# A change to a kernel

A Trainium2 kernel in raw Bass. Each change is traced through the code before it is run; then its result is given, and at the end why.

## The inputs

From the reference program:

~~~python
D_MODEL = 1024
BATCH = 1
SEQ = 256
DEPTH = 2
A_HEADS = 4
A_DK = 128
A_DV = 128
A_KD = A_HEADS * A_DK
A_WIDTH = A_HEADS * A_DV
A_CHUNK = 64
B_Q_HEADS = 8
B_KV_HEADS = 2
B_HEAD_DIM = 64
B_WIDTH = B_Q_HEADS * B_HEAD_DIM
B_KV_WIDTH = B_KV_HEADS * B_HEAD_DIM
WINDOW = 128
ROPE_DIM = B_HEAD_DIM // 4
ROPE_THETA = 500000.0
AB_IN_WIDTH = 2 * A_KD + 2 * A_WIDTH + B_WIDTH + 2 * B_KV_WIDTH
AB_OUT_WIDTH = A_WIDTH + B_WIDTH
POOL_WINDOWS = (2, 4, 8, 16)
POOL_GROUPS = 4
POOL_GROUP = D_MODEL // POOL_GROUPS
D_FF = 2816
CONV_WIDTH = 3
N_EVEN = (DEPTH + 1) // 2
N_ODD = DEPTH // 2
ALPHA = (2.0 * DEPTH) ** 0.25
BETA = (8.0 * DEPTH) ** -0.25
LN_EPS = 1e-5
RMS_EPS = 1e-6
F32 = jnp.float32
GRID_W = 64
CTX_LEN = 256
H_M = 4
DH_M = 128
M_W = H_M * DH_M
H_A = 8
H_KV = 2
DH_A = 64
A_Q = H_A * DH_A
A_KV = H_KV * DH_A
GQA_GROUP = H_A // H_KV
WIN_BLOCK = 128
ROPE_THETA_2 = 10000.0
AB_WIDTHS = (M_W, M_W, M_W, M_W, 4 * H_M, A_Q, A_KV, A_KV)
MIX_W = M_W + A_Q
H_C = 4
def setup_inputs(seed=0):
    out = dict(first_inputs(seed))
    for name, value in second_inputs(seed + 1).items():
        if name != "x":
            out[name + "_2"] = value
    return out
def setup_inputs(seed=0):
    import zlib
    import numpy as np
    out = dict(_drawn_inputs(seed))
    spreads = {}
    factors = {'ada_b': 2.78,
     'hgrn_norm_g': 8.0,
     'attn_sinks': 8.0,
     'pool_scale': 8.0,
     'ffn_conv_b': 8.0,
     'b_mod_2': 6.262,
     'ab_norm_w_2': 8.0,
     'ab_sink_2': 8.0,
     'gla_gate_up_2': 3.499,
     'gla_gate_b_2': 2.741,
     'gla_norm_w_2': 8.0,
     'peer_wq_2': 7.605,
     'peer_keys_2': 7.685,
     'peer_u_2': 8.0,
     'peer_v_2': 7.586}
    for name, (base, spread) in spreads.items():
        noise = np.random.default_rng([zlib.crc32(name.encode()), seed]).standard_normal(out[name].shape)
        drawn = base * np.exp(spread * noise) if base else spread * noise
        out[name] = __import__('jax').numpy.asarray(drawn.astype(out[name].dtype))
    for name, factor in factors.items():
        out[name] = (out[name] * factor).astype(out[name].dtype)
    return out
~~~

## The kernel

This version passes the check below. Parts that the changes do not touch are left out, as marked.

~~~python
from contextlib import ExitStack
import numpy as np
import concourse.bass as bass
from concourse import mybir
from concourse.alu_op_type import AluOpType as ALU
ACT = mybir.ActivationFunctionType
AX = mybir.AxisListType
F32 = mybir.dt.float32
I32 = mybir.dt.int32
U32 = mybir.dt.uint32
BF16 = mybir.dt.bfloat16
F32R = mybir.dt.float32r
# ... lines 13 to 21 left out
A_HEADS, A_DIM, GQA = 8, 64, 4
# ... lines 23 to 79 left out
def load(nc, name, pairs):
    with Stage(nc, name) as st:
        s_loaded = st.sem("loaded")
        with nc.Block() as block:
            @block.sync
            def _(sp):
                for dst, src in pairs:
                    sp.dma_start(dst, src).then_inc(s_loaded, 16)
                sp.wait_ge(s_loaded, 16 * len(pairs))
def products(nc, out, lhs, rhs, start, stop):
    for n, (a, b) in enumerate(((lhs[0], rhs[0]), (lhs[0], rhs[1]), (lhs[1], rhs[0]))):
# ... lines 91 to 94 left out
def split(nc, name, src, pair, ahead):
    with Stage(nc, name) as st:
        s_hi = st.sem("hi")
        chunks = src.shape[1]
        with nc.Block() as block:
# ... lines 100 to 103 left out
            def _(act):
                for k in range(chunks):
                    nc.scalar.activation(pair[0][:, k], src[:, k], ACT.Copy).then_inc(s_hi, 1)
            @block.vector
            def _(dve):
                for k in range(chunks):
                    dve.wait_ge(s_hi, k + 1)
                    nc.vector.tensor_tensor(pair[1][:, k], src[:, k], pair[0][:, k].bitcast(F32), ALU.subtract)
class Ahead:
# ... lines 113 to 118 left out
    def fetch(self, sp, m, bank, s_lo):
        for i in range(self.pieces):
# ... lines 121 to 123 left out
            src = self.weights[bass.ds(m, 1), :, i * self.width:(i + 1) * self.width].rearrange("a p c -> p (a c)")
            sp.dma_start(self.raw[:, slot, :], src).then_inc(self.s_loaded[slot], 16)
# ... lines 126 to 128 left out
def project(nc, name, weights, kc, rhs, t, segments, loads=(), into=None, host=None, quota=()):
    with Stage(nc, name) as st:
# ... lines 131 to 140 left out
        with nc.Block() as block:
            @block.sync
            def _(sp):
# ... lines 144 to 147 left out
                for dst, src in loads:
                    sp.dma_start(dst, src).then_inc(s_extra, 16)
# ... lines 150 to 235 left out
def token_major(nc, name, weights, n, xt, t, dst):
    with Stage(nc, name) as st:
# ... lines 238 to 245 left out
        with nc.Block() as block:
# ... lines 247 to 259 left out
            def _(pe):
                for k in range(KD):
                    pe.wait_ge(s_lo, k + 1)
                    for i in range(tiles):
                        for g, (a, b) in enumerate(groups):
# ... lines 265 to 268 left out
            def _(act):
# ... lines 270 to 275 left out
                for i in range(tiles):
                    for g, (a, b) in enumerate(groups):
                        nc.scalar.activation(dst[:, i, a:b], acc[:, i * len(groups) + g, 0:b - a], ACT.Copy)
def modulate(nc, name, h, pair, x, mods, shift, cols, ahead=None):
    with Stage(nc, name) as st:
        s_h, s_hi = st.sem("h"), st.sem("hi")
        n = len(cols)
        with nc.Block() as block:
# ... lines 284 to 288 left out
            def _(dve):
                for k in range(KD):
                    for i, c in enumerate(cols):
# ... lines 292 to 306 left out
def layer_norm(nc, name, x, sq, gain, bias, mean_of_d, then=None, hosted=None):
    with Stage(nc, name) as st:
# ... lines 309 to 321 left out
        with nc.Block() as block:
# ... lines 323 to 338 left out
            def _(dve):
                step = Steps(dve, s_step)
                def fold():
# ... lines 342 to 344 left out
                    for i, c in enumerate(then.cols):
# ... lines 346 to 679 left out
                @block.vector
                def _(dve):
                    nc.vector.memset(ubuf[:], 0.0).then_inc(s_zero, 1)
                    dve.sem_inc(s_tap, 6)
                    def lo(m, slot):
                        dve.wait_ge(s_hi, m + 1)
                        nc.vector.tensor_tensor(w[1][:, slot, :], raw[:, slot, :], w[0][:, slot, :].bitcast(F32),
                                                ALU.subtract).then_inc(s_lo, 1)
                    def hidden_lo(f):
                        dve.wait_ge(s_hidden_hi, f + 1)
                        nc.vector.tensor_tensor(hidden_pair[1][:, f, :], hidden[:, f % 2, :], hidden_pair[0][:, f, :].bitcast(F32),
                                                ALU.subtract).then_inc(s_hidden_lo, 1)
                    def body(f):
                        b = f % 2
                        dve.wait_ge(s_u, f + 1)
                        nc.vector.tensor_scalar(cbuf[:, b, :], ubuf[:, b, 0:T], conv[:, f:f + 1, 0],
                                                conv[:, f:f + 1, 3], ALU.mult, ALU.add).then_inc(s_tap, 1)
                        for j in (1, 2):
                            dve.wait_ge(s_tap, f * 3 + 6 + j)
                            nc.vector.scalar_tensor_tensor(cbuf[:, b, :], ubuf[:, b, j:j + T], conv[:, f:f + 1, j],
                                                           cbuf[:, b, :], ALU.mult, ALU.add).then_inc(s_tap, 1)
                        for m in (f * 2 + 4, f * 2 + 5):
                            if m < 2 * KF:
                                lo(m, m % 4)
                        if f >= 1:
                            hidden_lo(f - 1)
                        dve.wait_ge(s_silu, f + 1)
                        dve.wait_ge(s_summed, f * 2 + 6)
                        if f >= 2:
                            dve.wait_ge(s_hidden_lo, f - 1)
                        nc.vector.tensor_tensor(hidden[:, b, :], sbuf[:, b, :], acc[:, 2 * b + 1, 0:T], ALU.mult).then_inc(s_hidden, 1)
                        host.form(dve, up_quota[f])
                    for m in range(4):
                        lo(m, m)
                    for f in range(KF):
                        body(f)
                    hidden_lo(KF - 1)
        project(nc, name + "_down", down_ahead, KF, hidden_pair, T, (), into=(x, gate), host=host, quota=down_quota)
def decayed_scores(nc, name, q, k, directions, masks, at, off, ctx=None):
    with Stage(nc, name) as st:
        nd, last = len(directions), LEVELS + 1 + (ctx is not None)
        qd, kd = st.sb("qd", [P, 2, H, T]), st.sb("kd", [P, 2, H, T])
        near, far, exp_near, exp_far = (st.sb(n, [P, H, T]) for n in ("near", "far", "exp_near", "exp_far"))
        zeros = st.sb("zeros", [P, T])
        acc = st.ps("acc", [P, 2, H * NT, P])
        ctx_acc = st.ps("ctx_acc", [P, 2, H, T]) if ctx else None
        s_init, s_ready, s_scored, s_kept, s_exp, s_grown = (
            st.sem(n) for n in ("init", "ready", "scored", "kept", "exp", "grown"))
        plan = [(0, 0)] + [(d, level) for d in range(nd) for level in range(1, last + 1)]
        grown = lambda d, level: 2 * (d * last + level)
        kept = lambda n: sum(level <= LEVELS + 1 for _, level in plan[:n + 1])
        def halves(ap, size):
            return ap.rearrange("p h (b c s) -> p (h b) c s", c=2, s=size)
        def sides(d):
            return (0, 1) if directions[d][1] else (1, 0)
        with nc.Block() as block:
            @block.vector
            def _(dve):
                init = Steps(dve, s_init)
                init.done(nc.vector.memset(at, 0.0))
                init.done(nc.vector.memset(zeros[:], 0.0))
                init.done(nc.vector.memset(qd[:, 1], 0.0))
                init.link(nc.vector.memset(kd[:, 1], 0.0))
                nc.vector.tensor_scalar(qd[:, 0], q, float(nd), None, ALU.mult).then_inc(s_ready, 1)
                nc.vector.tensor_copy(kd[:, 0], k).then_inc(s_ready, 1)
                def keep(n):
                    d, level = plan[n]
                    if level > LEVELS + 1:
                        return
                    dve.wait_ge(s_scored, n + 1)
                    if level == LEVELS + 1:
                        ins = nc.vector.tensor_copy(off[d], acc[:, n % 2, 0:H, :])
                    else:
                        if n >= 1:
                            dve.wait_ge(s_kept, kept(n - 1))
                        ins = nc.vector.copy_predicated(at, over(masks[d][:, level, :], H * NT), acc[:, n % 2])
                    ins.then_inc(s_kept, 1)
                for n, (d, level) in enumerate(plan):
                    if n == 0:
                        continue
                    g, backwards = directions[d]
                    tc, sc = sides(d)
                    if level == 1:
                        nc.vector.tensor_copy(near[:], g).then_inc(s_grown, 1)
                        nc.vector.memset(far[:], 0.0).then_inc(s_grown, 1)
                        dve.wait_ge(s_grown, grown(d, 1))
                    b, size = n % 2, 2 ** (level - 1)
                    dve.wait_ge(s_exp, 2 * n)
                    if n >= 2:
                        dve.wait_ge(s_scored, n - 1)
                        dve.wait_ge(s_ready, 2 * n)
                    if level <= LEVELS + 1:
                        nc.vector.tensor_tensor(halves(qd[:, b], size)[:, :, tc], halves(q, size)[:, :, tc],
                                                halves(exp_near[:], size)[:, :, tc], ALU.mult).then_inc(s_ready, 1)
                        nc.vector.tensor_tensor(halves(kd[:, b], size)[:, :, sc], halves(k, size)[:, :, sc],
                                                halves(exp_far[:], size)[:, :, sc], ALU.mult).then_inc(s_ready, 1)
                    else:
                        nc.vector.tensor_tensor(qd[:, b], q, exp_near[:], ALU.mult).then_inc(s_ready, 1)
                        nc.vector.tensor_tensor(kd[:, b], ctx[0], exp_far[:], ALU.mult).then_inc(s_ready, 1)
                    if LEVELS < level < last:
                        cg = ctx[1][d]
                        init.link(nc.vector.memset(far[:], 0.0))
                        for h in range(H):
                            out, src = ((far[:, h, 1:T], cg[:, h, 0:T - 1]) if backwards else
                                        (far[:, h, T - 2::-1], cg[:, h, T - 1:0:-1]))
                            ins = nc.vector.tensor_tensor_scan(out, zeros[:, 0:T - 1], src, 0.0, ALU.add, ALU.add)
                        ins.then_inc(s_grown, 1)
                    keep(n - 1)
                keep(len(plan) - 1)
            @block.gpsimd
            def _(pool):
                for n, (d, level) in enumerate(plan):
                    if n == 0 or level == last:
                        continue
                    backwards = directions[d][1]
                    tc, sc = sides(d)
                    size = 2 ** (level - 1)
                    near_h, far_h = halves(near[:], size), halves(far[:], size)
# ... lines 798 to 807 stand in the diff
            def _(act):
                for n, (d, level) in enumerate(plan):
# ... lines 810 to 824 stand in the diff
                    for i in range(2):
                        nc.scalar.activation(ctx[2][:, i], ctx_acc[:, i], ACT.Copy)
            @block.tensor
            def _(pe):
                for n, (d, level) in enumerate(plan):
                    b = n % 2
                    pe.wait_ge(s_ready, 2 * n + 2)
                    if n >= 2:
                        pe.wait_ge(s_kept, kept(n - 2))
                    for h in range(H):
                        if level <= LEVELS:
                            for i in range(NT):
                                tile = slice(i * P, (i + 1) * P)
                                ins = nc.tensor.matmul(acc[:, b, h * NT + i, :], kd[:, b, h, tile], qd[:, b, h, tile],
                                                       start=True, stop=True)
                        elif level == LEVELS + 1:
                            tc, sc = sides(d)
                            ins = nc.tensor.matmul(acc[:, b, h, :], kd[:, b, h, sc * P:(sc + 1) * P],
                                                   qd[:, b, h, tc * P:(tc + 1) * P], start=True, stop=True)
                        else:
                            for i in range(2):
                                ins = nc.tensor.matmul(ctx_acc[:, i, h, :], kd[:, b, h, i * P:(i + 1) * P], qd[:, b, h, :],
                                                       start=(d == 0 and h % 2 == 0), stop=(d == nd - 1),
                                                       skip_group_check=True)
                    ins.then_inc(s_scored, 1)
def head_norm(nc, name, src, y, gate, weight, width, eps, ident, values=None):
    with Stage(nc, name) as st:
        tiles, chunks = y.shape[2] // P, y.shape[1]
        per_head = width // P
        o, sq = st.sb("o", [P, tiles, chunks, P]), st.sb("sq", [P, 2, per_head, P])
        stat = st.sb("stat", [P, tiles, H])
        turned = st.ps("turned", [P, chunks, tiles * P])
        if values:
            src = st.ps("values", [P, tiles, chunks, P])
        s_values, s_squared, s_step, s_root, s_scaled, s_turned = (
            st.sem(n) for n in ("values", "squared", "step", "root", "scaled", "turned"))
        in_bank = 512 // width
        with nc.Block() as block:
            @block.tensor
            def _(pe):
                if values:
                    for i in range(tiles):
                        for h in range(H):
                            terms = values(i, h)
                            for n, (score, value) in enumerate(terms):
                                ins = nc.tensor.matmul(src[:, i, h * per_head:(h + 1) * per_head, :].rearrange("p k c -> p (k c)"),
                                                       score, value, start=(n == 0), stop=(n == len(terms) - 1))
                            ins.then_inc(s_values, 1)
                for i in range(tiles):
                    pe.wait_ge(s_scaled, i + 1)
                    for c in range(chunks):
                        ins = nc.tensor.transpose(turned[:, c, i * P:(i + 1) * P], o[:, i, c, :], ident)
                    ins.then_inc(s_turned, 1)
            @block.scalar
            def _(act):
                for i in range(tiles):
                    for h in range(H):
                        n = i * H + h
                        if values:
                            act.wait_ge(s_values, (n // in_bank + 1) * in_bank)
                        if n >= 2:
                            act.wait_ge(s_squared, n - 1)
                        nc.scalar.activation(sq[:, n % 2], src[:, i, h * per_head:(h + 1) * per_head, :], ACT.Square,
                                             accum_out=stat[:, i, h:h + 1]).then_inc(s_squared, 1)
                act.wait_ge(s_step, 2)
                nc.scalar.activation(stat[:], stat[:], ACT.Sqrt).then_inc(s_root, 1)
            @block.vector
            def _(dve):
                step = Steps(dve, s_step)
                dve.wait_ge(s_squared, tiles * H)
                step.link(nc.vector.tensor_scalar(stat[:], stat[:], 1.0 / width, eps, ALU.mult, ALU.add))
                step.link(nc.vector.reciprocal(stat[:], stat[:]))
                dve.wait_ge(s_root, 1)
                for i in range(tiles):
                    nc.vector.tensor_tensor(o[:, i].rearrange("p (h k) c -> p h (k c)", h=H),
                                            src[:, i].rearrange("p (h k) c -> p h (k c)", h=H), bcast(stat[:, i], width),
                                            ALU.mult).then_inc(s_scaled, 1)
                dve.wait_ge(s_turned, tiles)
                for c in range(chunks):
                    nc.vector.scalar_tensor_tensor(y[:, c, :], turned[:, c, :], weight(c), gate[:, c, :], ALU.mult, ALU.mult)
# ... lines 905 to 959 left out
def attention(nc, name, tiles, keys, sinks, o, ident):
    with Stage(nc, name) as st:
# ... lines 962 to 971 left out
        (s_scores, s_step, s_arg, s_exp, s_turned, s_pt, s_values, s_div, s_o, s_back, s_out) = (
# ... lines 973 to 978 left out
        with nc.Block() as block:
            @block.tensor
            def _(pe):
                def score(n):
# ... lines 983 to 986 left out
                    if n >= 2:
                        pe.wait_ge(s_exp, EXPS * (n - 1))
# ... lines 989 to 991 left out
                def turn(n):
                    vs = tiles[items[n][0]][2]
                    pe.wait_ge(s_exp, EXPS * (n + 1))
# ... lines 995 to 1000 left out
                def value(n):
# ... lines 1002 to 1006 left out
                    for c in range(pair):
                        for j, v in enumerate(vs):
# ... lines 1009 to 1021 left out
            def _(dve):
# ... lines 1023 to 1028 left out
                def maximum(n):
# ... lines 1030 to 1039 left out
                    src = scores if mask is None else p
                    step.link(nc.vector.tensor_reduce(m[:, b], src[:, b, :, 0:w], AX.X, ALU.max))
                    step.link(nc.vector.scalar_tensor_tensor(m[:, b], m[:, b], A_DIM ** -0.5 if mask is None else 1.0, sk,
                                                             ALU.mult, ALU.max))
                    if n >= 2:
                        dve.wait_ge(s_exp, EXPS * (n - 1))
                    nc.vector.tensor_scalar(minus_m[:, b], m[:, b], -1.0, None, ALU.mult).then_inc(s_arg, 1)
                    nc.vector.tensor_tensor(sink[:, n % 3], sk, m[:, b], ALU.subtract).then_inc(s_arg, 1)
                def divide(n):
                    b = n % 3
                    dve.wait_ge(s_exp, EXPS * (n + 1))
# ... lines 1051 to 1065 left out
            def _(act):
                def exponentials(n):
# ... lines 1068 to 1073 left out
                    src, scale = (scores, A_DIM ** -0.5) if mask is None else (p, 1.0)
                    for c in range(pair):
                        nc.scalar.activation(p[:, b, c, 0:w], src[:, b, c, 0:w], ACT.Exp, bias=minus_m[:, b, c:c + 1],
                                             scale=scale, accum_out=denom[:, n % 3, c:c + 1]).then_inc(s_exp, 1)
                    nc.scalar.activation(sink[:, n % 3], sink[:, n % 3], ACT.Exp).then_inc(s_exp, 1)
# ... lines 1079 to 1092 left out
def pool_mixer(nc, name, h, w_pool, scale, inv_count_dram, x, gate):
    with Stage(nc, name) as st:
# ... lines 1095 to 1101 left out
        with nc.Block() as block:
# ... lines 1103 to 1107 left out
            def _(dve):
# ... lines 1109 to 1114 left out
                src, dst, size = a, b, 1
                for g, window in enumerate(POOL_WINDOWS):
                    ks = slice(2 * g, KD)
                    step.link(nc.vector.tensor_tensor(dst[:, ks, pad:], src[:, ks, pad:],
                                                      src[:, ks, pad - size:pad + T - size], ALU.add))
                    size *= 2
                    own = slice(2 * g, 2 * g + 2)
                    step.link(nc.vector.tensor_tensor(src[:, own, pad:], dst[:, own, pad:], over(inv_count[:, g, :], 2), ALU.mult))
                    step.link(nc.vector.tensor_tensor(h[:, own, :], src[:, own, pad:], h[:, own, :], ALU.subtract))
                    src, dst = dst, src
# ... lines 1125 to 1135 left out
def log_sigmoid_rows(nc, name, h, w_gates, gate_b, rows, u_cols, floors, ident):
    with Stage(nc, name) as st:
# ... lines 1138 to 1146 left out
        with nc.Block() as block:
# ... lines 1148 to 1165 left out
            def _(dve):
# ... lines 1167 to 1177 left out
                for d in range(2):
# ... lines 1179 to 1181 left out
                    def scan(out, src, op):
                        start = 0.0
                        for a in (0, T):
                            if d == 0:
                                o, s, end = out[:, a:a + T], src[:, a:a + T], out[:, T - 1:T]
                            else:
                                o = out[:, a + T - 1:(a - 1 if a else None):-1]
                                s, end = src[:, a + T - 1:(a - 1 if a else None):-1], out[:, 0:1]
# ... lines 1190 to 1209 left out
def mlstm(nc, name, q, k, v, rows, u_cols, floors, masks, select, o):
    with Stage(nc, name) as st:
# ... lines 1212 to 1218 left out
        s_one, s_qk, s_qk_out, s_row, s_big, s_arg, s_exp, s_w, s_num, s_div, s_out = (
# ... lines 1220 to 1225 left out
        with nc.Block() as block:
            @block.tensor
            def _(pe):
# ... lines 1229 to 1242 left out
                def weigh(n):
# ... lines 1244 to 1249 left out
                    for i in range(TILES):
# ... lines 1251 to 1254 left out
                        for j, (s, weight) in enumerate(terms):
# ... lines 1256 to 1263 left out
            def _(dve):
# ... lines 1265 to 1273 left out
                def weights(n):
                    h, b = items[n][0], n % 2
                    dve.wait_ge(s_exp, EXPS * (n + 1))
# ... lines 1277 to 1304 left out
            def _(act):
                def copies(n):
                    (h, d), b = items[n], n % 2
                    act.wait_ge(s_row, n + 1)
                    if n >= 2:
                        act.wait_ge(s_arg, 2 * n - 2)
                        act.wait_ge(s_exp, EXPS * (n - 1))
# ... lines 1312 to 1317 left out
                def exponentials(n):
# ... lines 1319 to 1324 left out
                    for s in range(2):
                        nc.scalar.activation(w_all[:, b, s, T:], big[:, b, T:], ACT.Exp, bias=u(s), scale=-1.0).then_inc(s_exp, 1)
                    act.wait_ge(s_arg, 2 * n + 2)
                    for s in range(2):
                        nc.scalar.activation(w_all[:, b, s, 0:T], w_all[:, b, s, 0:T], ACT.Exp, bias=u(s)).then_inc(s_exp, 1)
                        nc.scalar.activation(w_lat[:, b, s, :], w_lat[:, b, s, :], ACT.Exp, bias=u(s + 2)).then_inc(s_exp, 1)
# ... lines 1331 to 1491 left out
def fetched_experts(nc, name, rows, top, where, uv_rows, x, gate, iota, ident, upcoming=None):
    with Stage(nc, name) as st:
# ... lines 1494 to 1509 left out
        s_step, s_exp, s_chosen, s_scored, s_gelu, s_weighted, s_diag, s_summed, s_out, s_turned, s_added = (
# ... lines 1511 to 1518 left out
        with nc.Block() as block:
# ... lines 1520 to 1534 left out
            def _(dve):
                step = Steps(dve, s_step)
                def select(tile):
# ... lines 1538 to 1571 left out
                    nc.vector.tensor_tensor(best[:], best[:], bcast(total[:], TOPK), ALU.subtract).then_inc(s_exp, 1)
# ... lines 1573 to 1585 left out
                    dve.wait_ge(s_exp, 2 * tile + 2)
# ... lines 1587 to 1626 left out
            def _(act):
                def exponentials(tile):
                    act.wait_ge(s_exp, 2 * tile + 1)
                    nc.scalar.activation(best[:], best[:], ACT.Exp).then_inc(s_exp, 1)
# ... lines 1631 to 1767 left out
def hgrn_gates(nc, name, f, k, g, lb_raw):
    with Stage(nc, name) as st:
        share, lb, rest = st.sb("share", [P, H]), st.sb("lb", [P, H]), st.sb("rest", [P, H])
        s_step, s_sig, s_exp, s_clamped = st.sem("step"), st.sem("sig"), st.sem("exp"), st.sem("clamped")
        with nc.Block() as block:
            @block.scalar
            def _(act):
# ... lines 1775 to 1778 left out
                nc.scalar.activation(share[:], share[:], ACT.Exp).then_inc(s_exp, 1)
# ... lines 1780 to 1782 left out
            def _(dve):
                step = Steps(dve, s_step)
                step.done(nc.vector.tensor_tensor(share[:], lb_raw, lb_raw, ALU.subtract))
                dve.wait_ge(s_exp, 1)
# ... lines 1787 to 1839 left out
        before = vec("ln_g")[:, 3 * KD:4 * KD], vec("ln_b")[:, 3 * KD:4 * KD]
# ... lines 1841 to 1862 left out
def store(nc, name, out, src):
    with Stage(nc, name) as st:
        s_stored = st.sem("stored")
        with nc.Block() as block:
            @block.sync
            def _(sp):
                sp.dma_start(out, src).then_inc(s_stored, 16)
# ... lines 1870 to 1903 left out
def mixer_c(nc, d, ahead, h, pair, x, mods, vec, con):
    lat = slice(T, 2 * T)
    with Stage(nc, "mixc") as mix:
        gate = mix.sb("gate", [P, KD, T])
        y = mix.sb("y", [P, KD, T])
        with Stage(nc, "gla") as st:
# ... lines 1910 to 1942 left out
            with Stage(nc, "scores") as sc:
                at, offs = sc.sb("at", [P, H * NT, P]), [sc.sb(f"off{i}", [P, H, P]) for i in range(2)]
                ctx_at = sc.sb("ctx_at", [P, 2, H, T])
# ... lines 1946 to 1975 left out
def constants_of_shapes():
# ... lines 1977 to 1983 left out
    for level in range(1, LEVELS + 1):
        half = 2 ** (level - 1)
        same = s // (2 * half) == t // (2 * half)
        levels[0, :, level, :] = same & (s // half % 2 == 0) & (t // half % 2 == 1)
        levels[1, :, level, :] = levels[0, :, level, :].T
# ... lines 1989 to 2078 left out
~~~

## The check

Each version is built for the chip and then run in the instruction-level simulator with its race detector on. The run must end, and the outputs must be finite and agree with the reference within bounds. A version can fail by a data race, a semaphore race, a deadlock, NaN or inf, wrong values, a read of memory that it has not written, or a refusal by the build. The simulator fills memory that was never written with NaN and refuses most reads of bytes that still belong to an earlier tile.

## Change 1, to the kernel above

~~~diff
--- before.py
+++ after.py
@@ -798,10 +798,11 @@
                     edge = 0 if backwards else size - 1
                     blocks = H * T // (2 * size)
                     total = lambda c: near_h[:, :, c, edge:edge + 1].broadcast_to([P, blocks, size])
-                    pool.wait_ge(s_exp, 2 * n)
                     pool.wait_ge(s_grown, grown(d, level))
                     if level <= LEVELS:
+                        pool.wait_ge(s_exp, 2 * n - 1)
                         nc.gpsimd.tensor_tensor(far_h[:, :, sc], far_h[:, :, sc], total(tc), ALU.add).then_inc(s_grown, 1)
+                    pool.wait_ge(s_exp, 2 * n)
                     pool.wait_ge(s_grown, grown(d, level) + 1)
                     nc.gpsimd.tensor_tensor(near_h[:, :, tc], near_h[:, :, tc], total(sc), ALU.add).then_inc(s_grown, 1)
             @block.scalar
@@ -810,15 +811,15 @@
                     if n == 0:
                         continue
                     tc, sc = sides(d)
-                    act.wait_ge(s_grown, grown(d, level))
                     act.wait_ge(s_ready, 2 * n)
                     if level <= LEVELS + 1:
                         size = 2 ** (level - 1)
                         pairs = [(halves(a[:], size)[:, :, c], halves(b[:], size)[:, :, c])
-                                 for a, b, c in ((exp_near, near, tc), (exp_far, far, sc))]
+                                 for a, b, c in ((exp_far, far, sc), (exp_near, near, tc))]
                     else:
-                        pairs = [(exp_near[:], near[:]), (exp_far[:], far[:])]
-                    for out, src in pairs:
+                        pairs = [(exp_far[:], far[:]), (exp_near[:], near[:])]
+                    for i, (out, src) in enumerate(pairs):
+                        act.wait_ge(s_grown, grown(d, level) - 1 + i)
                         nc.scalar.activation(out, src, ACT.Exp).then_inc(s_exp, 1)
                 if ctx:
                     act.wait_ge(s_scored, len(plan))
~~~

### Trace

1. The hunks, in order.
 - Pool, removed line: `pool.wait_ge(s_exp, 2 * n)` no longer stands before both adds.
 - Pool, added lines: `2 * n - 1` guards the `far` add and `2 * n` guards the `near` add. Touches `far`, `near`, `s_exp`, `s_grown`.
 - Activation, removed line: the single `act.wait_ge(s_grown, grown(d, level))` ahead of both exponentials.
 - Activation, both `pairs` lists: order becomes `exp_far`, then `exp_near`.
 - Activation, loop: entry i waits for `grown(d, level) - 1 + i`. No shape, bank or allocation changes.

2. Which exponential does `s_exp` = 2n-1 denote? Only the Activation queue increments it, twice per n, from n = 1. The odd value is now `exp_far` and the even one is `exp_near`. For n = 1 the Pool `far` add waits for 1, so the read of `far` is complete before the overwrite. Its other operand, `near`, is only read, alongside another read by `exp_near`. The `near` add waits for 2, which closes its overwrite of what `exp_near` reads.

3. Do the products on Vector see both exponentials? `dve.wait_ge(s_exp, 2 * n)` still asks for both, in whichever order they are issued. Reuse of `exp_near` and `exp_far` is held by `act.wait_ge(s_ready, 2 * n)`, which is retained and counts both products of n-1.

4. Middle trip: d = 0, level 2, n = 2, with grown(0, 2) = 4. Pool at n = 1 waits for 2, adds into `far` (s_grown 3), waits for 3, then adds into `near` (s_grown 4). `exp_far` waits for 3, exactly the completed `far` add, and may overlap the `near` add, which touches no byte of `far`. `exp_near` waits for 4. The early start is sound here.

5. Trip at LEVELS + 1 with a context. Here grown - 1 is the Pool `far` add of level LEVELS. Vector then passes `s_exp` 2n before `memset(far[:], 0.0)`, so both exponentials have read. The last scan gives grown(d, level) + 1, and Pool's `near` add waits for that and gives the next even value. At `last`, `exp_far` waits for grown(d, last) - 1, which is the scan's increment. The scans share one in-order queue, with the increment on the last. That case closes too.

6. First trip: d = 0, level 1, n = 1, with grown(0, 1) = 2. Who makes s_grown 1? Vector issues `tensor_copy(near[:], g).then_inc(s_grown, 1)` first and `memset(far[:], 0.0).then_inc(s_grown, 1)` second. So value 1 means `near` is copied and value 2 means `far` is zeroed. The new Activation order waits for 2 - 1 + 0 = 1 and then reads `far[..., sc]`. The order of increments at level 1 is the reverse of the Pool order that step 4 relied on.

7. Does any other wait cover the memset? `s_ready` >= 2 comes from the `qd` and `kd` initialisation, issued before the `near` copy. Vector's own `dve.wait_ge(s_grown, grown(d, 1))` binds only Vector. Pool's wait for 2 binds only Pool. The architecture page of the Trainium skill says engines run independently and are ordered only through semaphores. The memset of 1024 fp32 per partition (H = 4, T = 256) is a write still to run or running when s_grown is 1, and the Activation read covers the same bytes. Nothing orders the two, so this is a write against a read in SBUF.

8. Does it recur? For d = 1, level 1, the wait is 2·(last + 1) - 1 = 2·last + 1, again the `near` copy's increment. `s_ready` 2n there comes from the products of the previous n, also issued before the copy. The same pair is unordered, with old `far` contents underneath. On d = 0 the bytes are unwritten by this stage, so an unwritten read is also possible, as a consequence of the same missing order.

9. Could the waits deadlock? Activation waits only for lower or equal counts than before, and Pool's `2 * n - 1` is reached by `exp_far`, which needs at most grown - 1. For n = 1 every count is reached from Vector's two increments. Only Vector and Pool add to s_grown, in a chain, so no wait is met by an unintended unordered increment.

10. Weighing: the Pool split and the later levels hold. The level 1 exponential of `far` is ordered only after the `near` copy and not after `memset(far[:], 0.0)`, at n = 1 and again at the second direction's start. The race exists on every run. An unwritten read is a lesser possibility at the same spot. The forecast is that the race detector reports a data race on `far`.

Verdict before the run: it fails with a data race (chance of passing: 4 in 100).

### Result

The version failed with a data race.

~~~text
RaceCondition: Single-core race (core 0)
READ(hgrn_scores_far) without proper synchronization with prior op WRITE(hgrn_scores_far) which is DVE instruction #151, but this READ is only synchronized with DVE instructions through #150.
Prior Instruction I-1189 : DVE Memset out=[dt.float32@hgrn_scores_far_set:[[1024, 128], [1, 1024]]] mode=Const constant=0  update:S[hgrn_scores_grown]++1
Current Instruction I-1302 : ACT Activation wait:S[hgrn_scores_grown]>=1 out=[dt.float32@hgrn_scores_exp_far_set:[[1024, 128], [2, 512]]] in=[dt.float32@hgrn_scores_far_set:[[1024, 128], [2, 512]], 0, 1, 0] func=ActivationFunctionType.Exp  update:S[hgrn_scores_exp]++1
~~~

## Trying a fix

Steps 6 to 8 found it: the READ of hgrn_scores_far in I-1302 waits for hgrn_scores_grown >= 1, the increment of the `near` copy, DVE #150; memset I-1189 is DVE #151. Swapping the two Vector lines makes the odd count mean `far` at both direction starts.

~~~diff
--- before.py
+++ after.py
@@ -761,6 +761,6 @@
                     tc, sc = sides(d)
                     if level == 1:
+                        nc.vector.memset(far[:], 0.0).then_inc(s_grown, 1)
                         nc.vector.tensor_copy(near[:], g).then_inc(s_grown, 1)
-                        nc.vector.memset(far[:], 0.0).then_inc(s_grown, 1)
                         dve.wait_ge(s_grown, grown(d, 1))
                     b, size = n % 2, 2 ** (level - 1)
~~~

At level 1, `exp_far` now waits for the memset's increment and `exp_near` for the copy's; Pool and Vector still wait for both. Totals of `s_grown` stay the same. At d = 1 both writes follow Vector's earlier wait on `s_exp`, which covers the last reads of `far` and `near`. The remaining risk is a hidden race at a later level; steps 4 and 5 find those counts sound. Chance of passing: 94 in 100.

The patched version passed the check.

The pass confirms that the counts at level 1 now match the new order of exponentials; it was not run on a chip. The patch cures the fault: `exp_far` waits for the increment of its own writer, in both directions, and no wait is added or raised. Nothing of the change is given up: `exp_far` still goes first, and Pool's split waits stay. The printed lines show no other place to mend.

## Why change 1 failed

A wait for a count protects a buffer only if that count cannot be reached before the buffer's writer has finished: it must include the writer's own increment or one that is ordered after the writer, as the last scan's increment is for the scans before it. The rule comes from the code's counts and the message. In the original kernel `act.wait_ge(s_grown, grown(d, level))` asked for both increments, so the order of Vector's two lines did not matter.

The read could return wrong values on a chip too. The architecture page of the Trainium skill says that unsynchronised concurrent access to the same memory is a real hazard. No run showed stale `far` values.

The trace in hindsight. The forecast was right. Step 6 decided it, by asking which instruction makes `s_grown` 1, and step 7 then ruled out the other waits as cover. The recounts in steps 4, 5 and 8 hold. In step 7, "the same bytes" is too wide: the message's pattern `[2, 512]` reads every second value, half of what the memset writes. The last sentence of step 9 holds only for the order among the increments: at level 1 the wait of `exp_far` was met by the increment of the `near` copy, which is not ordered after the memset. The message settles the first direction's pair. The second direction's race from step 8 follows from the code but no run showed it, and the possible read of unwritten bytes did not appear as a result either. The patched version removes the race in both directions, because its swap stands inside `if level == 1:` for every direction.

To carry over. When one wait for a full count is split into a wait per buffer on a shared semaphore, check at every producer, the first trip's initial writes included, that the count each new wait asks for cannot be reached before the writers of its buffer have finished.
